# SSD scan output computed token-major with unpadded operands and transposed back, with new handshakes around PSUM bank 7

A Trainium2 kernel in raw Bass, reviewed for correctness before it was run.

## The reference

~~~python
import jax, jax.numpy as jnp
from jax import lax
import numpy as np
D_MODEL = 1024
BATCH = 1
SEQ = 512
DEPTH = 2
N_A_LAYERS = DEPTH // 2
N_B_LAYERS = DEPTH - N_A_LAYERS
EPS = 1e-5
N_MOD = 9
D_FF = 2816
FFN_HALF = 0.5
SSM_EXPAND = 2
D_INNER = SSM_EXPAND * D_MODEL
SSM_HEADDIM = 64
SSM_HEADS = D_INNER // SSM_HEADDIM
SSM_GROUPS = 8
SSM_STATE = 128
CONV_WIDTH = 4
CHUNK = 128
CONV_DIM = D_INNER + 2 * SSM_GROUPS * SSM_STATE
IN_PROJ_DIM = D_INNER + CONV_DIM + SSM_HEADS
ATT_HEADS = 16
KV_HEADS = 4
HEAD_DIM = 64
WINDOW = 128
kernel_name = "yoco_mamba2_swa_sink_macaron_adaln"
def rmsnorm(x, w):
    xf = x.astype(jnp.float32)
    y = xf * lax.rsqrt(jnp.mean(xf * xf, axis=-1, keepdims=True) + EPS)
    return (y * w.astype(jnp.float32)).astype(x.dtype)
def modulate(h, shift, scale):
    return h * (1 + scale[:, None, :]) + shift[:, None, :]
def swiglu(h, w_gu, w_down):
    g, u = jnp.split(h @ w_gu, 2, axis=-1)
    return (jax.nn.silu(g) * u) @ w_down
def causal_dwconv(u, w, b):
    y = lax.conv_general_dilated(u, w[:, None, :], window_strides=(1,),
                                 padding=[(CONV_WIDTH - 1, 0)],
                                 dimension_numbers=("NWC", "WIO", "NWC"),
                                 feature_group_count=u.shape[-1])
    return y + b
def ssd_scan(x, dt, A, Bm, Cm):
    b, l, h, p = x.shape
    g, n = Bm.shape[-2:]
    r = h // g
    nc = l // CHUNK
    X = (x * dt[..., None]).reshape(b, nc, CHUNK, g, r, p)
    a = jnp.moveaxis((dt * A).reshape(b, nc, CHUNK, g, r), 2, -1)
    a_cs = jnp.cumsum(a, axis=-1)
    Bc = Bm.reshape(b, nc, CHUNK, g, n)
    Cc = Cm.reshape(b, nc, CHUNK, g, n)
    idx = jnp.arange(CHUNK)
    causal = idx[:, None] >= idx[None, :]
    seg = a_cs[..., :, None] - a_cs[..., None, :]
    Lmat = jnp.exp(jnp.where(causal, seg, -jnp.inf))
    CB = jnp.einsum("bclgn,bcsgn->bcgls", Cc, Bc)
    y_diag = jnp.einsum("bcgrls,bcsgrp->bclgrp", CB[:, :, :, None] * Lmat, X)
    decay_to_end = jnp.exp(a_cs[..., -1:] - a_cs)
    chunk_states = jnp.einsum("bclgn,bcgrl,bclgrp->bcgrpn", Bc, decay_to_end, X)
    chunk_decay = jnp.exp(a_cs[..., -1])
    def step(state, inp):
        s_c, d_c = inp
        return state * d_c[..., None, None] + s_c, state
    init = jnp.zeros((b, g, r, p, n), jnp.float32)
    _, prev = lax.scan(step, init, (jnp.moveaxis(chunk_states, 1, 0),
                                    jnp.moveaxis(chunk_decay, 1, 0)))
    prev = jnp.moveaxis(prev, 0, 1)
    y_off = jnp.einsum("bclgn,bcgrpn,bcgrl->bclgrp", Cc, prev, jnp.exp(a_cs))
    return (y_diag + y_off).reshape(b, l, h, p)
def mamba2_mixer(h, w_in, conv_w, conv_b, dt_bias, a_log, d_skip, norm_w, w_out):
    b, l, _ = h.shape
    f32 = jnp.float32
    z, xbc, dt = jnp.split(h @ w_in, [D_INNER, D_INNER + CONV_DIM], axis=-1)
    xbc = jax.nn.silu(causal_dwconv(xbc, conv_w, conv_b))
    xs, Bm, Cm = jnp.split(xbc, [D_INNER, D_INNER + SSM_GROUPS * SSM_STATE], axis=-1)
    dt = jax.nn.softplus(dt.astype(f32) + dt_bias.astype(f32))
    A = -jnp.exp(a_log.astype(f32))
    xs_h = xs.astype(f32).reshape(b, l, SSM_HEADS, SSM_HEADDIM)
    y = ssd_scan(xs_h, dt, A,
                 Bm.astype(f32).reshape(b, l, SSM_GROUPS, SSM_STATE),
                 Cm.astype(f32).reshape(b, l, SSM_GROUPS, SSM_STATE))
    y = y + d_skip.astype(f32)[:, None] * xs_h
    y = y.reshape(b, l, D_INNER) * jax.nn.silu(z.astype(f32))
    yg = y.reshape(b, l, SSM_GROUPS, D_INNER // SSM_GROUPS)
    yg = yg * lax.rsqrt(jnp.mean(yg * yg, axis=-1, keepdims=True) + EPS)
    y = yg.reshape(b, l, D_INNER) * norm_w.astype(f32)
    return y.astype(h.dtype) @ w_out
def to_bands(t):
    b, l = t.shape[:2]
    nb = l // WINDOW
    blocks = t.reshape(b, nb, WINDOW, *t.shape[2:])
    prev = jnp.pad(blocks[:, :-1], ((0, 0), (1, 0)) + ((0, 0),) * (blocks.ndim - 2))
    return jnp.concatenate([prev, blocks], axis=2)
def shared_kv(x, norm_w, shift, scale, w_kv, b_kv):
    b, l, _ = x.shape
    h = modulate(rmsnorm(x, norm_w), shift, scale)
    k, v = jnp.split(h @ w_kv + b_kv, 2, axis=-1)
    k = k.reshape(b, l, KV_HEADS, HEAD_DIM)
    v = v.reshape(b, l, KV_HEADS, HEAD_DIM)
    return to_bands(k), to_bands(v)
def swa_sink_attention(h, k_band, v_band, w_q, b_q, sinks, w_o, b_o):
    b, l, _ = h.shape
    nb = l // WINDOW
    r = ATT_HEADS // KV_HEADS
    f32 = jnp.float32
    q = (h @ w_q + b_q).reshape(b, nb, WINDOW, KV_HEADS, r, HEAD_DIM)
    s = jnp.einsum("bnqkrd,bnskd->bkrnqs", q.astype(f32), k_band.astype(f32)) * HEAD_DIM ** -0.5
    qpos = jnp.arange(WINDOW)[:, None] + WINDOW
    kpos = jnp.arange(2 * WINDOW)[None, :]
    local = (kpos <= qpos) & (kpos > qpos - WINDOW)
    mask = local[None] & ((jnp.arange(nb)[:, None, None] > 0) | (kpos[None] >= WINDOW))
    logits = jnp.where(mask, s, -jnp.inf)
    sink = sinks.astype(f32).reshape(1, KV_HEADS, r, 1, 1)
    m = jnp.maximum(jnp.max(logits, axis=-1), sink)
    p = jnp.exp(logits - m[..., None])
    denom = jnp.sum(p, axis=-1) + jnp.exp(sink - m)
    probs = (p / denom[..., None]).astype(v_band.dtype)
    o = jnp.einsum("bkrnqs,bnskd->bnqkrd", probs, v_band)
    return o.reshape(b, l, ATT_HEADS * HEAD_DIM) @ w_o + b_o
def setup_inputs(seed: int = 0) -> dict:
    key = jax.random.key(seed)
    ks = jax.random.split(key, 32)
    f32 = jnp.float32
    nrm = lambda k, shape, s: jax.random.normal(k, shape, f32) * s
    D = D_MODEL
    dt0 = jnp.exp(jax.random.uniform(ks[10], (N_A_LAYERS, SSM_HEADS), f32,
                                     np.log(1e-3), np.log(1e-1)))
    dt_bias = dt0 + jnp.log(-jnp.expm1(-dt0))
    return {
        "x": nrm(ks[0], (BATCH, SEQ, D), 1.0),
        "c": nrm(ks[1], (BATCH, D), 1.0),
        "ffn_norm_w": 1.0 + nrm(ks[2], (DEPTH, 2, D), 0.02),
        "ffn_w_gu": nrm(ks[3], (DEPTH, 2, D, 2 * D_FF), D ** -0.5),
        "ffn_w_down": nrm(ks[4], (DEPTH, 2, D_FF, D), D_FF ** -0.5),
        "mod_w": nrm(ks[5], (DEPTH, D, N_MOD * D), 0.5 * D ** -0.5),
        "mod_b": nrm(ks[6], (DEPTH, N_MOD * D), 0.02),
        "mix_norm_w": 1.0 + nrm(ks[7], (DEPTH, D), 0.02),
        "ssm_w_in": nrm(ks[8], (N_A_LAYERS, D, IN_PROJ_DIM), D ** -0.5),
        "ssm_conv_w": nrm(ks[9], (N_A_LAYERS, CONV_WIDTH, CONV_DIM), CONV_WIDTH ** -0.5),
        "ssm_conv_b": nrm(ks[11], (N_A_LAYERS, CONV_DIM), 0.02),
        "ssm_dt_bias": dt_bias,
        "ssm_a_log": jnp.log(jax.random.uniform(ks[12], (N_A_LAYERS, SSM_HEADS), f32, 1.0, 16.0)),
        "ssm_d": 1.0 + nrm(ks[13], (N_A_LAYERS, SSM_HEADS), 0.1),
        "ssm_norm_w": 1.0 + nrm(ks[14], (N_A_LAYERS, D_INNER), 0.02),
        "ssm_w_out": nrm(ks[15], (N_A_LAYERS, D_INNER, D), D_INNER ** -0.5),
        "kv_norm_w": 1.0 + nrm(ks[16], (D,), 0.02),
        "kv_mod_w": nrm(ks[17], (D, 2 * D), 0.5 * D ** -0.5),
        "kv_mod_b": nrm(ks[18], (2 * D,), 0.02),
        "w_kv": nrm(ks[19], (D, 2 * KV_HEADS * HEAD_DIM), D ** -0.5),
        "b_kv": nrm(ks[20], (2 * KV_HEADS * HEAD_DIM,), 0.02),
        "attn_w_q": nrm(ks[21], (N_B_LAYERS, D, ATT_HEADS * HEAD_DIM), D ** -0.5),
        "attn_b_q": nrm(ks[22], (N_B_LAYERS, ATT_HEADS * HEAD_DIM), 0.02),
        "attn_sinks": nrm(ks[23], (N_B_LAYERS, ATT_HEADS), 0.5),
        "attn_w_o": nrm(ks[24], (N_B_LAYERS, ATT_HEADS * HEAD_DIM, D), (ATT_HEADS * HEAD_DIM) ** -0.5),
        "attn_b_o": nrm(ks[25], (N_B_LAYERS, D), 0.02),
        "final_norm_w": 1.0 + nrm(ks[26], (D,), 0.02),
    }
def reference(x, c, ffn_norm_w, ffn_w_gu, ffn_w_down, mod_w, mod_b, mix_norm_w,
              ssm_w_in, ssm_conv_w, ssm_conv_b, ssm_dt_bias, ssm_a_log, ssm_d,
              ssm_norm_w, ssm_w_out, kv_norm_w, kv_mod_w, kv_mod_b, w_kv, b_kv,
              attn_w_q, attn_b_q, attn_sinks, attn_w_o, attn_b_o, final_norm_w):
    c_act = jax.nn.silu(c)
    k_band = v_band = None
    for i in range(DEPTH):
        if i == N_A_LAYERS:
            kv_shift, kv_scale = jnp.split(c_act @ kv_mod_w + kv_mod_b, 2, axis=-1)
            k_band, v_band = shared_kv(x, kv_norm_w, kv_shift, kv_scale, w_kv, b_kv)
        mod = c_act @ mod_w[i] + mod_b[i]
        sh1, sc1, g1, shm, scm, gm, sh2, sc2, g2 = jnp.split(mod, N_MOD, axis=-1)
        h = modulate(rmsnorm(x, ffn_norm_w[i, 0]), sh1, sc1)
        x = x + FFN_HALF * g1[:, None, :] * swiglu(h, ffn_w_gu[i, 0], ffn_w_down[i, 0])
        h = modulate(rmsnorm(x, mix_norm_w[i]), shm, scm)
        if i < N_A_LAYERS:
            j = i
            y = mamba2_mixer(h, ssm_w_in[j], ssm_conv_w[j], ssm_conv_b[j], ssm_dt_bias[j],
                             ssm_a_log[j], ssm_d[j], ssm_norm_w[j], ssm_w_out[j])
        else:
            j = i - N_A_LAYERS
            y = swa_sink_attention(h, k_band, v_band, attn_w_q[j], attn_b_q[j],
                                   attn_sinks[j], attn_w_o[j], attn_b_o[j])
        x = x + gm[:, None, :] * y
        h = modulate(rmsnorm(x, ffn_norm_w[i, 1]), sh2, sc2)
        x = x + FFN_HALF * g2[:, None, :] * swiglu(h, ffn_w_gu[i, 1], ffn_w_down[i, 1])
    return rmsnorm(x, final_norm_w)
_drawn_inputs = setup_inputs
def setup_inputs(seed=0):
    import zlib
    import numpy as np
    out = dict(_drawn_inputs(seed))
    spreads = {}
    factors = {'ffn_norm_w': 8.0,
     'mix_norm_w': 6.58,
     'ssm_conv_b': 21.217,
     'ssm_d': 200.0,
     'ssm_norm_w': 26.613,
     'kv_norm_w': 21.356,
     'kv_mod_b': 8.0,
     'b_kv': 64.0,
     'attn_b_q': 8.0,
     'attn_sinks': 200.0,
     'attn_b_o': 64.0,
     'final_norm_w': 23.397}
    for name, (base, spread) in spreads.items():
        noise = np.random.default_rng([zlib.crc32(name.encode()), seed]).standard_normal(out[name].shape)
        drawn = base * np.exp(spread * noise) if base else spread * noise
        out[name] = __import__('jax').numpy.asarray(drawn.astype(out[name].dtype))
    for name, factor in factors.items():
        out[name] = (out[name] * factor).astype(out[name].dtype)
    return out
~~~

## The kernel before

This version passed the check below.

Parts that the change does not touch are left out, as marked.

~~~python
from contextlib import ExitStack
import concourse.bass as bass
from concourse import mybir
F32 = mybir.dt.float32
F32R = mybir.dt.float32r
ALU = mybir.AluOpType
ACT = mybir.ActivationFunctionType
AX = mybir.AxisListType
P = 128
D = 1024
T = 512
DT = D // P
FF = 2816
FT = FF // P
DIN = 2048
HEADS, GROUPS, HPG, HDIM = 32, 8, 4, 64
NCH = T // P
KV, QH = 4, 16
EPS = 1e-5
MASKED = -3.0e38
RING = 4
ONE = 1
SLAB = 8 * P
GU_SLABS = 2 * FT
DOWN_SPJ = 3
FFN_SLABS = GU_SLABS + DOWN_SPJ * DT
IN_SLABS = 6 * GROUPS
OUT_SLABS = 2 * DT
KV_SLABS = 4
Q_SLABS = DT
O_SLABS = DT
S_FFN0 = 0
S_IN = S_FFN0 + FFN_SLABS
S_OUT = S_IN + IN_SLABS
S_FFN1 = S_OUT + OUT_SLABS
S_KV = S_FFN1 + FFN_SLABS
S_FFN2 = S_KV + KV_SLABS
S_Q = S_FFN2 + FFN_SLABS
S_O = S_Q + Q_SLABS
S_FFN3 = S_O + O_SLABS
SLABS = S_FFN3 + FFN_SLABS
(M_SH1A, M_SC1A, M_G1A, M_SHMA, M_SCMA, M_GMA, M_SH2A, M_SC2A, M_G2A, M_KVSH, M_KVSC,
 M_SH1B, M_SC1B, M_G1B, M_SHMB, M_SCMB, M_GMB, M_SH2B, M_SC2B, M_G2B) = range(20)
NMOD = 20
MOD_FIRST = 2
MOD_GU = GU_SLABS // 8
MOD_DOWN = 4
MOD_FFN = MOD_GU + MOD_DOWN
COLS = {}
# ... lines 50 to 55 left out
NCOLS = _at
SSM_CONV = GROUPS * 4 * 5
NSSM = SSM_CONV + 16 + 16
NROWS_S = 2 * HEADS
NROWS_A = KV * HDIM + QH
def trunk(nc, w_stream, w_mod, w_dt, x_in, cols_in, ssm_cols_in, ssm_rows_in, att_rows_in, out):
    ctx = ExitStack()
    with ctx:
        def sem(name):
            return ctx.enter_context(nc.semaphore(name))
        def sb(stack, name, shape, dt=F32):
            return stack.enter_context(nc.sbuf_tensor(name, shape, dt))
# ... lines 68 to 95 left out
        with ExitStack() as s:
# ... lines 97 to 101 left out
            ssm_cols = sb(s, "ssm_cols", [P, NSSM])
            dt_tok = sb(s, "dt_tok", [P, NCH, HEADS])
            a_tok = sb(s, "a_tok", [P, NCH, HEADS])
            dd_tok = sb(s, "dd_tok", [P, NCH, HEADS])
            a_hi_tok = sb(s, "a_hi_tok", [P, NCH, HEADS], F32R)
            a_lo_tok = sb(s, "a_lo_tok", [P, NCH, HEADS], F32R)
            after_r = sb(s, "after_r", [P, P], F32R)
            ones_r = sb(s, "ones_r", [P, P], F32R)
            upto = sb(s, "upto", [P, P])
            ident = sb(s, "ident", [P, P])
            with ExitStack() as r:
                wdt = sb(r, "wdt", [P, DT, HEADS])
                wdt_hi = sb(r, "wdt_hi", [P, DT, HEADS], F32R)
                wdt_lo = sb(r, "wdt_lo", [P, DT, HEADS], F32R)
                ssm_rows = sb(r, "ssm_rows", [P, NROWS_S])
                soft = sb(r, "soft", [P, 5, NCH * HEADS])
                after = sb(r, "after", [P, P])
            ta_hi = sb(s, "ta_hi", [P, HPG, P], F32R)
            ta_lo = sb(s, "ta_lo", [P, HPG, P], F32R)
            el = sb(s, "el", [P, HPG, P])
            ee = sumsq[:, :].rearrange("p (h l) -> p h l", h=HPG)
            gm_t = sb(s, "gm_t", [P, P])
            b_tok = sb(s, "b_tok", [P, P])
            x_pad = sb(s, "x_pad", [P, 2, 2, P])
            x_dec = sb(s, "x_dec", [P, HPG, HDIM])
            state = sb(s, "state", [P, 2, 2, P])
            chunk_dec = sb(s, "chunk_dec", [P, HPG])
        with ExitStack() as s:
            k_all = sb(s, "k_all", [P, 2, T])
            v_all = sb(s, "v_all", [P, NCH, KV * HDIM])
            att_rows = sb(s, "att_rows", [P, NROWS_A])
            with ExitStack() as r:
                sb(r, "gap", [P, 2 * D])
                hkv_hi = sb(r, "hkv_hi", [P, DT, T], F32R)
                hkv_lo = sb(r, "hkv_lo", [P, DT, T], F32R)
            q_all = sb(s, "q_all", [P, DT, T])
            q_cur = sb(s, "q_cur", [P, 2, T])
            k_pad = sb(s, "k_pad", [P, 2, P + T])
            v_pad = sb(s, "v_pad", [P, NCH, 2, P])
            o_hi = sb(s, "o_hi", [P, DT, T], F32R)
            o_lo = sb(s, "o_lo", [P, DT, T], F32R)
# ... lines 143 to 149 left out
        bank = [ctx.enter_context(nc.psum_tensor(f"bank{i}", [P, T], F32)) for i in range(8)]
        raw_loaded = [sem(f"raw_loaded{i}") for i in range(RING)]
        w_hi, w_lo, slab_used = sem("w_hi"), sem("w_lo"), sem("slab_used")
        in_loaded, x_loaded, ssm_loaded, att_loaded = sem("in_loaded"), sem("x_loaded"), sem("ssm_loaded"), sem("att_loaded")
# ... lines 154 to 169 left out
        def prep_hi(act, b4, l, width=SLAB):
            s = l % RING
            act.wait_ge(raw_loaded[s], 16 * (b4 + l // RING) + 16)
            act.wait_ge(slab_used, 4 * b4 + l + 1)
            nc.scalar.activation(w_hi_sb[:, s, 0:width], raw[:, s, 0:width], ACT.Copy).then_inc(w_hi, 1)
        def prep_lo(dve, b4, l, width=SLAB):
            s = l % RING
            dve.wait_ge(w_hi, 4 * b4 + l + 1)
            nc.vector.tensor_tensor(w_lo_sb[:, s, 0:width], raw[:, s, 0:width], w_hi_sb[:, s, 0:width],
                                    ALU.subtract).then_inc(w_lo, 1)
        def product3(ps, s_hi, s_lo, m_hi, m_lo, start, stop):
            nc.tensor.matmul(ps, s_hi, m_hi, start=start, stop=False)
            nc.tensor.matmul(ps, s_hi, m_lo, start=False, stop=False)
            return nc.tensor.matmul(ps, s_lo, m_hi, start=False, stop=stop)
        def use_slab(pe, b4, l, ps, m_hi, m_lo, k0=0, tiles=8, ktiles=8, ready=None):
            s = l % RING
            pe.wait_ge(w_lo, 4 * b4 + l + 1)
            for k in range(tiles):
# ... lines 188 to 190 left out
                mm = product3(ps, w_hi_sb[:, s, w], w_lo_sb[:, s, w], m_hi[:, k0 + k, :], m_lo[:, k0 + k, :],
                              k0 + k == 0, k0 + k == ktiles - 1)
            mm.then_inc(slab_used, 1)
        def use_pair(pe, b4, l, banks, m_hi, m_lo, ready=None):
            for k in range(8):
# ... lines 196 to 198 left out
                for q in range(2):
# ... lines 200 to 204 left out
                    if k == 7:
                        mm.then_inc(slab_used, 1)
        def mod_block(dve, v, k, first=False):
            if first:
                dve.wait_ge(first_loaded[8 * v + k], 16)
# ... lines 210 to 217 left out
            else:
                dve.wait_ge(mod_step, 8 * v + k)
                nc.vector.scalar_tensor_tensor(mod_acc[:, :], w, c_act[:, k:k + 1], mod_acc[:, :],
                                               ALU.mult, ALU.add).then_inc(mod_step, 1)
        def mod_sum(pe, v, first=False):
            pe.wait_ge(mod_step, 8 * v + 8)
            if not first:
                pe.wait_ge(mod_col, v)
            for j in range(DT):
                mm = nc.tensor.matmul(bank[7][:, j:j + 1], mod_acc[:, j * P:(j + 1) * P], ones[:, 0:1],
                                      start=True, stop=True)
            mm.then_inc(mod_mm, 1)
        def mod_collect(dve, v):
            dve.wait_ge(mod_mm, v + 1)
            b = cols[:, COLS["modb"][0]:COLS["modb"][1]].rearrange("p (v j) -> p v j", j=DT)
            nc.vector.tensor_tensor(mod[:, v, :], bank[7][:, 0:DT], b[:, v, :], ALU.add).then_inc(mod_col, 1)
        def load_mod(sp, m, slot, first=False):
            if not first:
                sp.wait_ge(mod_step, m - 1)
# ... lines 237 to 246 left out
        def stat_tensor(pe, st):
            pe.wait_ge(ss_step, 9 * st)
            nc.tensor.matmul(bank[6][:, :], ones[:, :], sumsq[:, :], start=True, stop=False)
            pe.wait_ge(sq_ready, ONE + 8 * st)
            nc.tensor.matmul(bank[6][:, :], ones[:, :], tmp[:, 0, :], start=False, stop=True).then_inc(stat_done, 1)
        def rstd_scalar(act, st):
            nc.scalar.activation(spare[:, 10 + st:11 + st], eps[:, 0:1], ACT.Ln)
# ... lines 254 to 288 left out
        def widths(l, spj):
            return 6 * P if spj == DOWN_SPJ and l % spj == spj - 1 else SLAB
        def project_tensor(pe, n0, ktiles, spj, body, m_hi, m_lo, ready, st, last=False, mod0=None):
            def turn(i, _):
                b4 = n0 // 4 + i * (body * spj // RING)
# ... lines 294 to 302 left out
            stat_tensor(pe, st)
        def project_scalar(act, n0, spj, body, st, last=False):
            def turn(i, end):
                b4 = n0 // 4 + i * (body * spj // RING)
# ... lines 307 to 314 left out
            project_turns(act, body, last, turn)
        def project_vector(dve, n0, spj, body, gate, st, last=False, mod0=None):
            clear_sum(dve)
            def turn(i, end):
# ... lines 319 to 351 left out
        def down_mod(mod0):
            return None if mod0 is None else mod0 + MOD_GU
        def ffn_tensor(pe, k, n0, hs, st, mod0=None, last=False):
            def turn(i, v, part):
                b4 = n0 // 4 + i
                for u in range(2):
                    use_pair(pe, b4, 2 * u, bank[2 * u:2 * u + 2], h_hi, h_lo,
                             (lambda j: pe.wait_ge(h_lo_ready, 8 * hs + j + 1)) if u == 0 else None)
                if part == 1:
                    mod_sum(pe, v)
            ffn_turns(pe, mod0, turn)
            project_tensor(pe, n0 + GU_SLABS, FT, DOWN_SPJ, 4, a_hi, a_lo,
                           lambda f: pe.wait_ge(a_lo_ready, ONE + FT * k + f + 1), st, last, down_mod(mod0))
        def ffn_scalar(act, k, n0, st, mod0=None, last=False):
            def turn(i, v, part):
                b4 = n0 // 4 + i
                for u in range(2):
# ... lines 369 to 374 left out
                    act.wait_ge(a_ready, ONE + FT * k + f + 1)
                    nc.scalar.activation(a_hi[:, f, :], tmp[:, 1, :], ACT.Copy).then_inc(a_hi_ready, 1)
            ffn_turns(act, mod0, turn)
            project_scalar(act, n0 + GU_SLABS, DOWN_SPJ, 4, st, last)
        def ffn_vector(dve, k, n0, g, st, mod0, cols_before, last=False):
            def turn(i, v, part):
                b4 = n0 // 4 + i
# ... lines 382 to 396 left out
                    mod_collect(dve, v)
            ffn_turns(dve, mod0, turn)
            dve.wait_ge(mod_col, g + 1)
            nc.vector.tensor_scalar(gate_col[:, :], mod[:, g, :], 0.5, None, ALU.mult).then_inc(col_step, 1)
            dve.wait_ge(col_step, cols_before + 1)
            project_vector(dve, n0 + GU_SLABS, DOWN_SPJ, 4, lambda j: gate_col[:, bass.ds(j, 1)], st, last,
                           down_mod(mod0))
        wdt_split, dtp_done, soft_act, soft_dve, dec_done = (
            sem("wdt_split"), sem("dtp_done"), sem("soft_act"), sem("soft_dve"), sem("dec_done"))
        ssm_consts = sem("ssm_consts")
        z_read, conv_init, conv_step = sem("z_read"), sem("conv_init"), sem("conv_step")
        silu_x, silu_z = sem("silu_x"), sem("silu_z")
        ta_ready, turned, seg_ready, sum_ready = sem("ta_ready"), sem("turned"), sem("seg_ready"), sem("sum_ready")
        el_ready, ee_ready = sem("el_ready"), sem("ee_ready")
        cd_ready = sem("cd_ready")
        g_ready, mixed, y_done, st_done, state_ready = (
            sem("g_ready"), sem("mixed"), sem("y_done"), sem("st_done"), sem("state_ready"))
        gate_step, gsq_ready, gstat_done, grs_step = (
            sem("gate_step"), sem("gsq_ready"), sem("gstat_done"), sem("grs_step"))
        yn_ready, y_hi_ready, y_lo_ready = sem("yn_ready"), sem("y_hi_ready"), sem("y_lo_ready")
        cb = bank[4][:, 3 * P:4 * P]
        chunk = [slice(c * P, (c + 1) * P) for c in range(NCH)]
        def scan_a_tensor(pe, g, pp, c):
            if c == 0:
                pe.wait_ge(silu_x, 4 * g + 4)
            for i in range(2):
                nc.tensor.transpose(bank[4][:, i * P:(i + 1) * P], xs[:, pp, i, chunk[c]], ident[:, :])
            nc.tensor.transpose(bank[4][:, 2 * P:3 * P], bc[:, pp, 0, chunk[c]], ident[:, :])
            nc.tensor.matmul(cb, bc[:, pp, 0, chunk[c]], bc[:, pp, 1, chunk[c]], start=True, stop=True).then_inc(turned, 1)
            pe.wait_ge(ta_ready, 4 * g + c + 1)
            for n, (tri, ready) in enumerate(((after_r, seg_ready), (ones_r, sum_ready))):
                for part in (ta_hi, ta_lo):
                    mm = nc.tensor.matmul(bank[5 + n][:, :], tri[:, :], part[:, :, :].rearrange("p h l -> p (h l)"),
                                          start=(part is ta_hi), stop=(part is ta_lo))
                mm.then_inc(ready, 1)
        def scan_b_tensor(pe, g, c):
            pe.wait_ge(mixed, 4 * g + c + 1)
            if c:
                pe.wait_ge(state_ready, 3 * g + c)
            for pair in range(2):
                ps = bank[2 + pair][:, chunk[c]]
                for r in range(2):
                    mm = nc.tensor.matmul(ps, x_pad[:, r, pair, :], el[:, 2 * pair + r, :],
                                          start=(r == 0), stop=(c == 0 and r == 1))
                if c:
                    for r in range(2):
                        mm = nc.tensor.matmul(ps, state[:, r, pair, :], ee[:, 2 * pair + r, :],
                                              start=False, stop=(r == 1))
            mm.then_inc(y_done, 1)
            if c < NCH - 1:
                nc.tensor.matmul(bank[7][:, 0:HPG * HDIM], b_tok[:, :], x_dec[:, :, :].rearrange("p h d -> p (h d)"),
                                 start=True, stop=True).then_inc(st_done, 1)
        def ssm_tensor(pe):
            n4 = S_IN // 4
            ready = lambda j: pe.wait_ge(h_lo_ready, 8 * 1 + j + 1)
            use_pair(pe, n4, 0, bank[0:2], h_hi, h_lo, ready)
            pe.wait_ge(wdt_split, 2)
            for c in range(NCH):
                for k in range(DT):
                    mm = product3(bank[4][:, c * HEADS:(c + 1) * HEADS], h_hi[:, k, chunk[c]], h_lo[:, k, chunk[c]],
                                  wdt_hi[:, k, :], wdt_lo[:, k, :], k == 0, k == DT - 1)
            mm.then_inc(dtp_done, 1)
            use_pair(pe, n4, 2, bank[2:4], h_hi, h_lo)
            pe.wait_ge(soft_dve, SOFT_A + 1)
            pe.wait_ge(ssm_consts, 6)
            nc.tensor.matmul(bank[5][:, 0:NCH * HEADS], after[:, :], a_tok[:, :, :].rearrange("p c h -> p (c h)"),
                             start=True, stop=True).then_inc(dec_done, 1)
            def group(i, pp, last=False):
                g = 2 * i + pp
                b4 = n4 + 1 + 3 * i
                def slab(s):
                    if s < 2:
                        pe.wait_ge(conv_step, 3 * (4 * g + 3 + s))
                    elif s < 4:
                        pe.wait_ge(z_read, 2 * g + s - 1)
                    else:
                        pe.wait_ge(conv_step, 3 * (4 * g + 1 + s))
                    use_slab(pe, b4, 6 * pp + s, bank[s % 2][:, :], h_hi, h_lo)
                slab(0)
                scan_a_tensor(pe, g, pp, 0)
                slab(1)
                for c in range(NCH):
                    if c and not last:
                        slab(c + 1)
                    if c in (1, 2) and last:
                        pe.wait_ge(z_read, 2 * g + c)
                        pe.wait_ge(y_lo_ready, ONE + 8)
                        use_slab(pe, b4, 6 * pp + c + 1, bank[c - 1][:, :], y_hi, y_lo, 0, 8, 16)
                    scan_b_tensor(pe, g, c)
                    if c < NCH - 1:
                        scan_a_tensor(pe, g, pp, c + 1)
                if not last:
                    slab(5)
                for t in range(2):
                    pe.wait_ge(gsq_ready, 2 * g + t + 1)
                    mm = nc.tensor.matmul(bank[7][:, :], ones[:, :], zs[:, t, :], start=(t == 0), stop=(t == 1))
                mm.then_inc(gstat_done, 1)
            with pe.Fori(0, GROUPS // 2 - 1) as i:
                group(i, 0)
                group(i, 1)
            group(GROUPS // 2 - 1, 0)
            group(GROUPS // 2 - 1, 1, last=True)
            def turn(i, first):
                for part in range(1 if first else 0, 2):
                    for jj in range(2):
                        if part == 0:
                            pe.wait_ge(x_ready, 8 + 2 * i - 1 + jj)
                        use_slab(pe, S_OUT // 4 + i, 2 * part + jj, bank[jj][:, :], y_hi, y_lo, 8 * part, 8, 16,
                                 (lambda f: pe.wait_ge(y_lo_ready, ONE + f + 1)) if first else None)
            turn(0, True)
            with pe.Fori(1, DT // 2) as i:
                turn(i, False)
            stat_tensor(pe, 2)
        SOFT_A = 17
# ... lines 511 to 513 left out
        def conv_tile(pp, t):
            return xs[:, pp, t, :] if t < 2 else bc[:, pp, t - 2, :]
        def conv_scalar(act, g, pp, t, used, ps):
            act.wait_ge(slab_used, used)
            nc.scalar.activation(conv_tile(pp, t), ps, ACT.Identity, bias=conv_cols(g, t, 4),
                                 scale=conv_cols(g, t, 3)).then_inc(conv_init, 1)
        def conv_vector(dve, g, pp, t, ps):
            y = conv_tile(pp, t)
            dve.wait_ge(conv_init, 4 * g + t + 1)
# ... lines 523 to 531 left out
        def ssm_scalar(act):
            n4 = S_IN // 4
            act.wait_ge(ssm_loaded, 48)
            nc.scalar.activation(wdt_hi[:, :, :], wdt[:, :, :], ACT.Copy).then_inc(wdt_split, 1)
            prep_hi(act, n4, 2)
            prep_hi(act, n4, 3)
# ... lines 538 to 540 left out
            prep_hi(act, n4, 5)
            act.wait_ge(soft_dve, 2)
            nc.scalar.activation(soft[:, 2, :], soft[:, 1, :], ACT.Exp).then_inc(soft_act, 1)
            nc.scalar.activation(ssm_rows[:, HEADS:2 * HEADS], ssm_rows[:, HEADS:2 * HEADS], ACT.Exp).then_inc(soft_act, 1)
# ... lines 545 to 553 left out
            def group(i, pp, last=False):
# ... lines 555 to 557 left out
                def z_copy(t):
                    act.wait_ge(slab_used, used + t + 1)
                    if t == 0:
                        act.wait_ge(gstat_done, ONE + g)
                    nc.scalar.activation(zs[:, t, :], bank[t][:, :], ACT.Copy).then_inc(z_read, 1)
                def scan(c):
                    act.wait_ge(seg_ready, 4 * g + c + 1)
                    nc.scalar.activation(el[:, :, :].rearrange("p h l -> p (h l)"), bank[5][:, :],
                                         ACT.Exp).then_inc(el_ready, 1)
                    act.wait_ge(sum_ready, 4 * g + c + 1)
                    nc.scalar.activation(sumsq[:, :], bank[6][:, :],
                                         ACT.Exp).then_inc(ee_ready, 1)
                for s in range(6):
                    if 1 < s < (4 if last else 6):
                        prep_hi(act, b4, 6 * pp + s + 2)
                    if not last and s >= 3:
                        conv_scalar(act, g + 1, 1 - pp, s - 3, used + s, bank[(s - 3) % 2][:, :])
                    if 1 <= s <= 2:
                        z_copy(s - 1)
                    if 1 <= s <= 4:
                        scan(s - 1)
                    if s == 1:
                        prep_hi(act, b4, 6 * pp + 2)
                        prep_hi(act, b4, 6 * pp + 3)
                for t in range(2):
                    act.wait_ge(z_read, 2 * g + t + 1)
                    nc.scalar.activation(zs[:, t, :], zs[:, t, :], ACT.Silu).then_inc(silu_z, 1)
                if not last:
                    silu_tiles(act, g + 1, 1 - pp, range(2))
                for t in range(2):
                    act.wait_ge(gate_step, 4 * g + 2 * t + 2)
                    nc.scalar.activation(zs[:, t, :], tmp[:, t, :], ACT.Square).then_inc(gsq_ready, 1)
                if not last:
                    conv_scalar(act, g + 1, 1 - pp, 3, used + 6, bank[1][:, :])
                    silu_tiles(act, g + 1, 1 - pp, range(2, 4))
# ... lines 593 to 597 left out
                for t in range(2):
                    act.wait_ge(yn_ready, 2 * g + t + 1)
                    nc.scalar.activation(y_hi[:, 2 * g + t, :], tmp[:, t, :], ACT.Copy).then_inc(y_hi_ready, 1)
            with act.Fori(0, GROUPS // 2 - 1) as i:
                group(i, 0)
# ... lines 603 to 617 left out
        def ssm_vector(dve):
# ... lines 619 to 621 left out
            def link(ins):
                step[0] += 1
                ins.then_inc(soft_dve, 1)
                dve.wait_ge(soft_dve, step[0])
            dve.wait_ge(wdt_split, 1)
            nc.vector.tensor_tensor(wdt_lo[:, :, :], wdt[:, :, :], wdt_hi[:, :, :], ALU.subtract).then_inc(wdt_split, 1)
# ... lines 628 to 636 left out
            dve.wait_ge(dtp_done, 1)
            link(nc.vector.tensor_tensor(v.rearrange("p (c h) -> p c h", c=NCH),
                                         bank[4][:, 0:NCH * HEADS].rearrange("p (c h) -> p c h", c=NCH), bias, ALU.add))
            link(nc.vector.scalar_tensor_tensor(na, v, -1.0, v, ALU.mult, ALU.min))
            dve.wait_ge(soft_act, 1)
# ... lines 642 to 645 left out
            link(nc.vector.tensor_scalar(na, s2, 1.0 / 17, None, ALU.mult))
            for odd in (15, 13, 11, 9, 7, 5, 3):
                link(nc.vector.scalar_tensor_tensor(na, na, 1.0 / odd, s2, ALU.add, ALU.mult))
            link(nc.vector.scalar_tensor_tensor(na, na, 1.0, sv, ALU.add, ALU.mult))
            link(nc.vector.tensor_scalar(v, v, 0.0, None, ALU.max))
            link(nc.vector.scalar_tensor_tensor(dtv, na, 2.0, v, ALU.mult, ALU.add))
            dve.wait_ge(soft_act, 2)
            ea = ssm_rows[:, HEADS:2 * HEADS].unsqueeze(1).broadcast_to([P, NCH, HEADS])
            nc.vector.scalar_tensor_tensor(a_tok[:, :, :], dt_tok[:, :, :], -1.0, ea, ALU.mult, ALU.mult).then_inc(soft_dve, 1)
            dve.wait_ge(soft_dve, SOFT_A + 1)
            conv_vector(dve, 0, 0, 2, bank[2])
            conv_vector(dve, 0, 0, 3, bank[3])
            dve.wait_ge(soft_act, 3)
            nc.vector.tensor_tensor(a_lo_tok[:, :, :], a_tok[:, :, :], a_hi_tok[:, :, :], ALU.subtract).then_inc(soft_dve, 1)
            nc.vector.tensor_tensor(dd_tok[:, :, :], dd_tok[:, :, :], dt_tok[:, :, :], ALU.mult).then_inc(soft_dve, 1)
            nc.vector.memset(x_pad[:, :, :, :], 0.0).then_inc(soft_dve, 1)
            nc.vector.memset(state[:, :, :, :], 0.0).then_inc(soft_dve, 1)
            dve.wait_ge(soft_dve, SOFT_A + 5)
            dve.wait_ge(ssm_consts, 6)
            def by_head(tok, c, g):
                return tok[:, c, :].rearrange("p (g h) -> p g h", h=HPG)[:, g, :]
            def decays(g, c):
                u = upto[:, :].unsqueeze(1).broadcast_to([P, HPG, P])
                for ta, tok in ((ta_hi, a_hi_tok), (ta_lo, a_lo_tok)):
                    a = by_head(tok, c, g).unsqueeze(2).broadcast_to([P, HPG, P])
                    op = nc.vector.tensor_tensor(ta[:, :, :], u, a, ALU.mult)
                op.then_inc(ta_ready, 1)
            def group(i, pp, last=False):
                g = 2 * i + pp
                b4 = n4 + 1 + 3 * i
                def mix(c):
                    dve.wait_ge(turned, 4 * g + c + 1)
                    xt = bank[4][:, 0:2 * P].rearrange("p (q r d) -> p q r d", q=2, r=2)
                    dt = by_head(dt_tok, c, g).rearrange("p (q r) -> p q r", q=2)
                    for r in range(2):
                        nc.vector.tensor_tensor(x_pad[:, r, :, r * HDIM:(r + 1) * HDIM], xt[:, :, r, :],
                                                dt[:, :, r].unsqueeze(2).broadcast_to([P, 2, HDIM]), ALU.mult)
                    dd = by_head(dd_tok, c, g).unsqueeze(2).broadcast_to([P, HPG, HDIM])
                    nc.vector.tensor_tensor(x_dec[:, :, :], bank[4][:, 0:2 * P].rearrange("p (h d) -> p h d", h=HPG), dd,
                                            ALU.mult)
                    nc.vector.tensor_copy(b_tok[:, :], bank[4][:, 2 * P:3 * P])
                    nc.vector.tensor_tensor(gm_t[:, :], cb, upto[:, :], ALU.mult).then_inc(g_ready, 1)
                    dve.wait_ge(g_ready, 4 * g + c + 1)
                    dve.wait_ge(el_ready, 4 * g + c + 1)
                    nc.vector.tensor_tensor(el[:, :, :], el[:, :, :], gm_t[:, :].unsqueeze(1).broadcast_to([P, HPG, P]),
                                            ALU.mult)
                    dve.wait_ge(ee_ready, 4 * g + c + 1)
                    nc.vector.tensor_copy(chunk_dec[:, :], ee[:, :, P - 1]).then_inc(cd_ready, 1)
                    dve.wait_ge(cd_ready, 4 * g + c + 1)
                    nc.vector.tensor_tensor(ee[:, :, :], ee[:, :, :],
                                            bc[:, pp, 1, chunk[c]].unsqueeze(1).broadcast_to([P, HPG, P]),
                                            ALU.mult).then_inc(mixed, 1)
                def carry(c):
                    dve.wait_ge(st_done, 3 * g + c + 1)
                    dve.wait_ge(mixed, 4 * g + c + 1)
                    for h in range(HPG):
                        r = h % 2
                        cur = state[:, r, h // 2, r * HDIM:(r + 1) * HDIM]
                        new = bank[7][:, h * HDIM:(h + 1) * HDIM]
                        if c == 0:
                            last_op = nc.vector.tensor_copy(cur, new)
                        else:
                            last_op = nc.vector.scalar_tensor_tensor(cur, cur, chunk_dec[:, h:h + 1], new,
                                                                     ALU.mult, ALU.add)
                    last_op.then_inc(state_ready, 1)
                    dve.wait_ge(state_ready, 3 * g + c + 1)
                for s in range(6):
                    if 1 < s < (4 if last else 6):
                        prep_lo(dve, b4, 6 * pp + s + 2)
                    if not last and s >= 3:
                        conv_vector(dve, g + 1, 1 - pp, s - 3, bank[(s - 3) % 2])
                    if 2 <= s <= 4:
                        carry(s - 2)
                    if 1 <= s <= 4:
                        mix(s - 1)
                    if 1 <= s <= 3:
                        decays(g, s)
                    if s == 1:
                        prep_lo(dve, b4, 6 * pp + 2)
                        prep_lo(dve, b4, 6 * pp + 3)
                dve.wait_ge(y_done, 4 * g + NCH)
                dve.wait_ge(silu_z, 2 * g + 2)
                dve.wait_ge(y_lo_ready, ONE + 2 * g)
                for t in range(2):
                    nc.vector.scalar_tensor_tensor(tmp[:, t, :], xs[:, pp, t, :],
                                                   ssm_cols[:, bass.ds(2 * g + (SSM_CONV + t), 1)],
                                                   bank[2 + t][:, :], ALU.mult, ALU.add).then_inc(gate_step, 1)
                    dve.wait_ge(gate_step, 4 * g + 2 * t + 1)
                    nc.vector.tensor_tensor(tmp[:, t, :], tmp[:, t, :], zs[:, t, :], ALU.mult).then_inc(gate_step, 1)
                if not last:
                    conv_vector(dve, g + 1, 1 - pp, 3, bank[1])
                    decays(g + 1, 0)
                dve.wait_ge(grs_step, 2 * g + 2)
                for t in range(2):
                    dve.wait_ge(gate_step, 4 * g + 2 * t + 2)
                    nc.vector.scalar_tensor_tensor(tmp[:, t, :], tmp[:, t, :],
# ... lines 742 to 771 left out
        def kv_tensor(pe):
# ... lines 773 to 775 left out
            for l in range(2, 4):
                pe.wait_ge(w_lo, 4 * n4 + l + 1)
                for c in range(NCH):
                    for k in range(DT):
                        w = slice(k * P, (k + 1) * P)
                        mm = product3(bank[l][:, chunk[c]], hkv_hi[:, k, chunk[c]], hkv_lo[:, k, chunk[c]],
                                      w_hi_sb[:, l, w], w_lo_sb[:, l, w], k == 0, k == DT - 1)
                mm.then_inc(slab_used, 1)
        def kv_scalar(act):
            n4 = S_KV // 4
# ... lines 786 to 794 left out
        def kv_vector(dve):
# ... lines 796 to 803 left out
            for l in range(2, 4):
                dve.wait_ge(slab_used, RING + S_KV + l + 1)
                o = slice((l - 2) * P, (l - 1) * P)
                nc.vector.tensor_tensor(v_all[:, :, o], bank[l][:, :].rearrange("p (c d) -> p c d", c=NCH),
                                        att_rows[:, o].unsqueeze(1).broadcast_to([P, NCH, P]), ALU.add).then_inc(v_ready, 1)
        att_consts, bq_ready, q_ready, gb_step = sem("att_consts"), sem("bq_ready"), sem("q_ready"), sem("gb_step")
        pad_ready, q_cur_ready, scored = sem("pad_ready"), sem("q_cur_ready"), sem("scored")
# ... lines 811 to 814 left out
        def att_tensor(pe):
# ... lines 816 to 821 left out
            def scores(kt, n):
# ... lines 823 to 826 left out
                if half == 0:
                    pe.wait_ge(q_cur_ready, 4 * kt + tt + 1)
                pe.wait_ge(masked, ONE + 2 * (u - 1 if n > 1 else 8 * kt))
                for ab in range(2):
                    for b in range(2):
                        q0 = (2 * half + b) * P
                        mm = nc.tensor.matmul(bank[2 * half + ab][:, b * 2 * P:(b + 1) * 2 * P],
                                              q_cur[:, tt % 2, q0:q0 + P], k_pad[:, ab, q0:q0 + 2 * P],
                                              start=True, stop=True)
                    mm.then_inc(scored, 1)
            def turn(kt, n):
                half = n % 2
                pe.wait_ge(normed, 8 * kt + n + 1)
                for ab in range(2):
                    for b in range(2):
                        for part in range(2):
                            if half == 0 and b == 0 and part == 0:
                                continue
                            mm = nc.tensor.transpose(bank[4 + ab][:, (2 * b + part) * P:(2 * b + part + 1) * P],
                                                     probs[:, n % 3, 2 * ab + b, part * P:(part + 1) * P], ident_a[:, :])
                    mm.then_inc(probs_turned, 1)
            def values(kt, n):
                tt, half = n // 2, n % 2
# ... lines 850 to 853 left out
                for b in range(2):
                    blk = 2 * half + b
                    parts = [(ab, part) for part in range(2) for ab in range(2) if blk + part > 0]
                    for m, (ab, part) in enumerate(parts):
                        mm = nc.tensor.matmul(bank[6 + tt % 2][:, blk * P:(blk + 1) * P], v_pad[:, blk - 1 + part, ab, :],
                                              probs_t[:, ab, 2 * b + part, :], start=(m == 0), stop=(m == len(parts) - 1))
                mm.then_inc(o_done, 1)
            with pe.Fori(0, 2) as kt:
                for n in range(3):
# ... lines 863 to 869 left out
        def att_scalar(act):
            act.wait_ge(bq_ready, 1)
            with act.Fori(0, 2) as i:
                for u in range(2):
                    prep_hi(act, S_Q // 4 + i, 2 * u + 2)
                    prep_hi(act, S_Q // 4 + i, 2 * u + 3)
                    for t in range(2 * u, 2 * u + 2):
                        act.wait_ge(slab_used, RING + S_Q + 4 * i + t + 1)
                        nc.scalar.activation(q_all[:, 4 * i + t, :], bank[t][:, :], ACT.Identity,
                                             bias=bq8[:, bass.ds(4 * i + t, 1)], scale=HDIM ** -0.5).then_inc(q_ready, 1)
            act.wait_ge(q_ready, ONE + 8)
            def copy_q(kt, tt):
                if tt >= 2:
                    act.wait_ge(scored, ONE + 2 * (8 * kt + 2 * tt - 2))
                else:
                    act.wait_ge(scored, ONE + 16 * kt)
                nc.scalar.activation(q_cur[:, tt % 2, :], q_all[:, 4 * kt + tt, :], ACT.Copy).then_inc(q_cur_ready, 1)
            def exponentials(kt, n):
                u = 8 * kt + n
# ... lines 889 to 894 left out
            def turned(kt, n):
                lo = P if n % 2 == 0 else 0
                for ab in range(2):
                    act.wait_ge(probs_turned, 2 * (8 * kt + n) + ab + 1)
                    nc.scalar.activation(probs_t[:, ab, :, :].rearrange("p n q -> p (n q)")[:, lo:],
                                         bank[4 + ab][:, lo:], ACT.Copy).then_inc(pt_ready, 1)
            def output_hi(kt, tt):
                act.wait_ge(o_done, ONE + 8 * kt + 2 * tt + 2)
                nc.scalar.activation(o_hi[:, 4 * kt + tt, :], bank[6 + tt % 2][:, :], ACT.Copy).then_inc(o_hi_ready, 1)
            with act.Fori(0, 2) as kt:
                copy_q(kt, 0)
# ... lines 906 to 918 left out
        def att_vector(dve):
            b = COLS["b_q"][0]
            nc.vector.tensor_scalar(bq8[:, :], cols[:, b:b + DT], HDIM ** -0.5, None, ALU.mult).then_inc(bq_ready, 1)
            nc.vector.tensor_tensor(gb_o[:, :], mod[:, M_GMB, :], col("b_o"), ALU.mult).then_inc(gb_step, 1)
            dve.wait_ge(gb_step, 1)
# ... lines 924 to 1156 left out
        def _(pe):
            pe.wait_ge(slab_used, RING)
            for j in range(DT):
                pe.wait_ge(first_sq_ready, j + 1)
                mm = nc.tensor.matmul(bank[6][:, :], ones[:, :], first_sq[:, j, :], start=(j == 0), stop=(j == DT - 1))
            mm.then_inc(stat_done, 1)
            mod_sum(pe, 0, first=True)
            mod_sum(pe, 1)
# ... lines 1165 to 1219 left out
def kernel(**inputs):
# ... lines 1221 to 1225 left out
    args = [nc.dram_tensor(n, a.shape, mybir.dt.from_np(a.dtype), kind="ExternalInput").ap() for n, a in arrays.items()]
    out = nc.dram_tensor("trunk_out", (P, DT, T), F32, kind="ExternalOutput").ap()
# ... lines 1228 to 1232 left out
~~~

## The change

The scan no longer pads each head's `x` and state to 128 columns with zeros. `x_dt` and `state` become dense `[P, HPG, HDIM]` tensors, and each head's output is a 64-column matmul with `el` or `ee` as the stationary operand, which leaves tokens on partitions in the upper half of bank 7. ScalarE copies that result to `y_tok`, and TensorE transposes it into banks 2 and 3, where the gating code expects channels on partitions. The work per chunk shrinks, and the two zeroing memsets disappear.

~~~diff
--- before.py
+++ after.py
@@ -121,11 +121,12 @@
             el = sb(s, "el", [P, HPG, P])
             ee = sumsq[:, :].rearrange("p (h l) -> p h l", h=HPG)
             gm_t = sb(s, "gm_t", [P, P])
             b_tok = sb(s, "b_tok", [P, P])
-            x_pad = sb(s, "x_pad", [P, 2, 2, P])
+            x_dt = sb(s, "x_dt", [P, HPG, HDIM])
             x_dec = sb(s, "x_dec", [P, HPG, HDIM])
-            state = sb(s, "state", [P, 2, 2, P])
+            state = sb(s, "state", [P, HPG, HDIM])
+            y_tok = sb(s, "y_tok", [P, HPG * HDIM])
             chunk_dec = sb(s, "chunk_dec", [P, HPG])
         with ExitStack() as s:
             k_all = sb(s, "k_all", [P, 2, T])
             v_all = sb(s, "v_all", [P, NCH, KV * HDIM])
@@ -408,14 +409,16 @@
         silu_x, silu_z = sem("silu_x"), sem("silu_z")
         ta_ready, turned, seg_ready, sum_ready = sem("ta_ready"), sem("turned"), sem("seg_ready"), sem("sum_ready")
         el_ready, ee_ready = sem("el_ready"), sem("ee_ready")
         cd_ready = sem("cd_ready")
-        g_ready, mixed, y_done, st_done, state_ready = (
-            sem("g_ready"), sem("mixed"), sem("y_done"), sem("st_done"), sem("state_ready"))
+        g_ready, mixed, y_done, y_copied, y_turned, st_done, state_ready = (
+            sem("g_ready"), sem("mixed"), sem("y_done"), sem("y_copied"), sem("y_turned"), sem("st_done"),
+            sem("state_ready"))
         gate_step, gsq_ready, gstat_done, grs_step = (
             sem("gate_step"), sem("gsq_ready"), sem("gstat_done"), sem("grs_step"))
         yn_ready, y_hi_ready, y_lo_ready = sem("yn_ready"), sem("y_hi_ready"), sem("y_lo_ready")
         cb = bank[4][:, 3 * P:4 * P]
+        y_ps = bank[7][:, HPG * HDIM:2 * HPG * HDIM]
         chunk = [slice(c * P, (c + 1) * P) for c in range(NCH)]
         def scan_a_tensor(pe, g, pp, c):
             if c == 0:
                 pe.wait_ge(silu_x, 4 * g + 4)
@@ -432,21 +435,23 @@
         def scan_b_tensor(pe, g, c):
             pe.wait_ge(mixed, 4 * g + c + 1)
             if c:
                 pe.wait_ge(state_ready, 3 * g + c)
-            for pair in range(2):
-                ps = bank[2 + pair][:, chunk[c]]
-                for r in range(2):
-                    mm = nc.tensor.matmul(ps, x_pad[:, r, pair, :], el[:, 2 * pair + r, :],
-                                          start=(r == 0), stop=(c == 0 and r == 1))
-                if c:
-                    for r in range(2):
-                        mm = nc.tensor.matmul(ps, state[:, r, pair, :], ee[:, 2 * pair + r, :],
-                                              start=False, stop=(r == 1))
-            mm.then_inc(y_done, 1)
+                pe.wait_ge(y_copied, 4 * g + c)
             if c < NCH - 1:
                 nc.tensor.matmul(bank[7][:, 0:HPG * HDIM], b_tok[:, :], x_dec[:, :, :].rearrange("p h d -> p (h d)"),
                                  start=True, stop=True).then_inc(st_done, 1)
+            for h in range(HPG):
+                ps = y_ps[:, h * HDIM:(h + 1) * HDIM]
+                mm = nc.tensor.matmul(ps, el[:, h, :], x_dt[:, h, :], start=True, stop=(c == 0))
+                if c:
+                    mm = nc.tensor.matmul(ps, ee[:, h, :], state[:, h, :], start=False, stop=True)
+            mm.then_inc(y_done, 1)
+        def turn_y_tensor(pe, g, c):
+            pe.wait_ge(y_copied, 4 * g + c + 1)
+            for t in range(2):
+                mm = nc.tensor.transpose(bank[2 + t][:, chunk[c]], y_tok[:, t * P:(t + 1) * P], ident[:, :])
+            mm.then_inc(y_turned, 1)
         def ssm_tensor(pe):
             n4 = S_IN // 4
             ready = lambda j: pe.wait_ge(h_lo_ready, 8 * 1 + j + 1)
             use_pair(pe, n4, 0, bank[0:2], h_hi, h_lo, ready)
@@ -481,13 +486,16 @@
                     if c in (1, 2) and last:
                         pe.wait_ge(z_read, 2 * g + c)
                         pe.wait_ge(y_lo_ready, ONE + 8)
                         use_slab(pe, b4, 6 * pp + c + 1, bank[c - 1][:, :], y_hi, y_lo, 0, 8, 16)
+                    if c:
+                        turn_y_tensor(pe, g, c - 1)
                     scan_b_tensor(pe, g, c)
                     if c < NCH - 1:
                         scan_a_tensor(pe, g, pp, c + 1)
                 if not last:
                     slab(5)
+                turn_y_tensor(pe, g, NCH - 1)
                 for t in range(2):
                     pe.wait_ge(gsq_ready, 2 * g + t + 1)
                     mm = nc.tensor.matmul(bank[7][:, :], ones[:, :], zs[:, t, :], start=(t == 0), stop=(t == 1))
                 mm.then_inc(gstat_done, 1)
@@ -573,8 +581,11 @@
                     if not last and s >= 3:
                         conv_scalar(act, g + 1, 1 - pp, s - 3, used + s, bank[(s - 3) % 2][:, :])
                     if 1 <= s <= 2:
                         z_copy(s - 1)
+                    if s >= 2:
+                        act.wait_ge(y_done, 4 * g + s - 1)
+                        nc.scalar.activation(y_tok[:, :], y_ps, ACT.Copy).then_inc(y_copied, 1)
                     if 1 <= s <= 4:
                         scan(s - 1)
                     if s == 1:
                         prep_hi(act, b4, 6 * pp + 2)
@@ -657,11 +668,9 @@
             conv_vector(dve, 0, 0, 3, bank[3])
             dve.wait_ge(soft_act, 3)
             nc.vector.tensor_tensor(a_lo_tok[:, :, :], a_tok[:, :, :], a_hi_tok[:, :, :], ALU.subtract).then_inc(soft_dve, 1)
             nc.vector.tensor_tensor(dd_tok[:, :, :], dd_tok[:, :, :], dt_tok[:, :, :], ALU.mult).then_inc(soft_dve, 1)
-            nc.vector.memset(x_pad[:, :, :, :], 0.0).then_inc(soft_dve, 1)
-            nc.vector.memset(state[:, :, :, :], 0.0).then_inc(soft_dve, 1)
-            dve.wait_ge(soft_dve, SOFT_A + 5)
+            dve.wait_ge(soft_dve, SOFT_A + 3)
             dve.wait_ge(ssm_consts, 6)
             def by_head(tok, c, g):
                 return tok[:, c, :].rearrange("p (g h) -> p g h", h=HPG)[:, g, :]
             def decays(g, c):
@@ -674,16 +683,12 @@
                 g = 2 * i + pp
                 b4 = n4 + 1 + 3 * i
                 def mix(c):
                     dve.wait_ge(turned, 4 * g + c + 1)
-                    xt = bank[4][:, 0:2 * P].rearrange("p (q r d) -> p q r d", q=2, r=2)
-                    dt = by_head(dt_tok, c, g).rearrange("p (q r) -> p q r", q=2)
-                    for r in range(2):
-                        nc.vector.tensor_tensor(x_pad[:, r, :, r * HDIM:(r + 1) * HDIM], xt[:, :, r, :],
-                                                dt[:, :, r].unsqueeze(2).broadcast_to([P, 2, HDIM]), ALU.mult)
-                    dd = by_head(dd_tok, c, g).unsqueeze(2).broadcast_to([P, HPG, HDIM])
-                    nc.vector.tensor_tensor(x_dec[:, :, :], bank[4][:, 0:2 * P].rearrange("p (h d) -> p h d", h=HPG), dd,
-                                            ALU.mult)
+                    xt = bank[4][:, 0:2 * P].rearrange("p (h d) -> p h d", h=HPG)
+                    for scaled, by in ((x_dt, dt_tok), (x_dec, dd_tok)):
+                        factor = by_head(by, c, g).unsqueeze(2).broadcast_to([P, HPG, HDIM])
+                        nc.vector.tensor_tensor(scaled[:, :, :], xt, factor, ALU.mult)
                     nc.vector.tensor_copy(b_tok[:, :], bank[4][:, 2 * P:3 * P])
                     nc.vector.tensor_tensor(gm_t[:, :], cb, upto[:, :], ALU.mult).then_inc(g_ready, 1)
                     dve.wait_ge(g_ready, 4 * g + c + 1)
                     dve.wait_ge(el_ready, 4 * g + c + 1)
@@ -696,17 +701,18 @@
                                             bc[:, pp, 1, chunk[c]].unsqueeze(1).broadcast_to([P, HPG, P]),
                                             ALU.mult).then_inc(mixed, 1)
                 def carry(c):
                     dve.wait_ge(st_done, 3 * g + c + 1)
+                    dve.wait_ge(y_done, 4 * g + c + 1)
                     dve.wait_ge(mixed, 4 * g + c + 1)
-                    for h in range(HPG):
-                        r = h % 2
-                        cur = state[:, r, h // 2, r * HDIM:(r + 1) * HDIM]
-                        new = bank[7][:, h * HDIM:(h + 1) * HDIM]
-                        if c == 0:
-                            last_op = nc.vector.tensor_copy(cur, new)
-                        else:
-                            last_op = nc.vector.scalar_tensor_tensor(cur, cur, chunk_dec[:, h:h + 1], new,
+                    if c == 0:
+                        last_op = nc.vector.tensor_copy(state[:, :, :].rearrange("p h d -> p (h d)"),
+                                                        bank[7][:, 0:HPG * HDIM])
+                    else:
+                        for h in range(HPG):
+                            last_op = nc.vector.scalar_tensor_tensor(state[:, h, :], state[:, h, :],
+                                                                     chunk_dec[:, h:h + 1],
+                                                                     bank[7][:, h * HDIM:(h + 1) * HDIM],
                                                                      ALU.mult, ALU.add)
                     last_op.then_inc(state_ready, 1)
                     dve.wait_ge(state_ready, 3 * g + c + 1)
                 for s in range(6):
@@ -722,9 +728,9 @@
                         decays(g, s)
                     if s == 1:
                         prep_lo(dve, b4, 6 * pp + 2)
                         prep_lo(dve, b4, 6 * pp + 3)
-                dve.wait_ge(y_done, 4 * g + NCH)
+                dve.wait_ge(y_turned, 4 * g + NCH)
                 dve.wait_ge(silu_z, 2 * g + 2)
                 dve.wait_ge(y_lo_ready, ONE + 2 * g)
                 for t in range(2):
                     nc.vector.scalar_tensor_tensor(tmp[:, t, :], xs[:, pp, t, :],
~~~

## The check

The check is the build for the chip, then a run in the instruction-level simulator with its race detector on. The run must end, and the outputs must be finite and agree with the reference within bounds. The ways it can end:

A. it passes
B. a data race: two accesses to the same memory (SBUF, PSUM or DRAM) that nothing orders, a PSUM bank conflict among them
C. a semaphore race: a wait that different increments can meet, or an increment or clear that is not ordered with a wait and can change what the wait sees
D. deadlock or hang: instructions wait on each other for ever, whether the build finds the cycle, the simulator stops, or the run times out
E. NaN or inf turns up in an output or on the way
F. wrong values: finite, but they differ from the reference by more than the check allows
G. a read of memory that was never written or still holds another tile's data, or an access out of bounds
H. the build refuses the kernel: no space, an operand or instruction that the hardware rules do not allow, or a check of the builder such as low-precision accumulation
I. the chip stops the program with an error

## The review, before the run

**Bank 7 (least trusted).** The state product uses columns 0:256 and `y_ps` uses 256:512.
- PE writes both parts before `y_done`. The ScalarE copy waits `y_done >= 4g+s-1`, which for s=2..5 gives 4g+1..4g+4. `carry(c)` waits `y_done >= 4g+c+1`. Neither reader overlaps that chunk's PE writes.
- The next writes, in `scan_b_tensor(c+1)`, wait `state_ready >= 3g+c+1` and `y_copied >= 4g+c+1`, so both readers have finished.
- The gate statistic overwrites the whole bank. It follows `turn_y_tensor(g, 3)`, which waits `y_copied >= 4g+4`.
- Chunk 0 of the next group waits `mixed`. That follows `el_ready`, hence ScalarE's earlier work on the previous group.
- One pair stays unordered. ScalarE's `y_ps` copy and VectorE's `carry` reads both start on the same `y_done`, in one bank. The columns are disjoint and both are reads, so no bytes race. The Trainium skill's PSUM page counts read against read on one bank as a collision on silicon. A detector that needs a write in the pair stays silent; one that treats any two engines in a bank as a conflict reports it.

**Accumulation bits.** Each head's group closes before the next head's `start=True`. The state product is a complete group of its own. Clearing the bank's bits leaves data intact, as bank 4's packed transposes already rely on.

**`x_dt`, `x_dec`, `b_tok`.** The state product now precedes the y products, so `st_done` no longer implies that y is finished. The added `dve.wait_ge(y_done, 4 * g + c + 1)` restores this before `mix(c+1)` writes. Across groups, `y_turned >= 4g+4` covers it.

**`state`.** The same wait protects it from being overwritten while the `ee` products read it. Chunk 0 never reads it and `carry(0)` writes all 256 columns, so dropping the memset is safe. `x_dt` is likewise fully written.

**`y_tok`.** The copy for chunk c+1 waits for `scan_b(c+1)`, which PE issues after `turn_y(c)`. The group boundary works the same way.

**`el`, `ee`.** ScalarE rewrites them only after `seg_ready` and `sum_ready` of the next `scan_a`, which PE issues after `scan_b`.

**Banks 2 and 3.** Transposes follow `scan_b` of the same group's chunk 0, hence VectorE's gating of the previous group. VectorE reads them only after four `y_turned` increments.

**Deadlock.** At s=2 ScalarE needs slab 1 and `scan_b(0)`, both issued before PE blocks in `turn_y(0)`. At s=3 it needs slab 2 and `scan_b(1)`; at s=4, slab 3 and `scan_b(2)`; at s=5, slab 4 and `scan_b(3)`. Each precedes the matching `turn_y`. `slab(5)` needs conv tile 1, which VectorE finishes at s=4. The last group omits slabs and convolutions but keeps all four copies and turns. No cycle appears.

**Counts.** `y_done`, `y_copied` and `y_turned` each gain four per group, from one engine each, and every wait is at least 1. `soft_dve` reaches 17+1+2 = 20, matching `SOFT_A + 3`.

**Layout.** `matmul(ps, el[:, h, :], x_dt[:, h, :])` sums over source tokens and gives `[l, d]`. The `ee`/`state` product sums over the state dimension. Columns `h*64+d` split into tiles of two heads, so transpose t matches `xs[:, pp, t, :]`.

**Space and aliasing.** The changed tensors shrink from 4096 to 3072 bytes per partition. They start 1792 floats past `ta_hi`, beyond the 1600 floats of the released setup tensors, so they do not alias `soft` or `after`.

**Numerics.** The arithmetic is the same fp32 work plus an fp32 transpose already in use.

Everything except the bank 7 read pair is closed by a line. That pair has no write and no shared bytes.

A 0.61, B 0.28, C 0.01, D 0.03, E 0.01, F 0.02, G 0.01, H 0.02, I 0.01

Forecast: A

## The result

The version failed with a data race.

~~~text
PsumBankConflict: PSUM bank conflict (core 0): DVE READ(bank7) and the earlier Activation READ(bank7) both use PSUM bank 7, partitions 0-31, and nothing orders them: the earlier instruction is Activation instruction #180 and engine DVE is only synchronized with Activation instructions through #178. Two engines may not access one 2048-byte PSUM bank within the same 32-partition quadrant at the same time, reads included and whether or not their bytes overlap (here partitions 0-127 on Activation and 0-127 on DVE): the bank is one single-ported RAM per partition and the hardware does not arbitrate. On trn2 the NEFF runs to completion and NRT reports TRAINIUM_NC_ERROR_TYPE_PSUM_COLLISION (NRT_EXEC_COMPLETED_WITH_ERR, code 1004), a colliding read can return corrupted data and a colliding Activation or DVE write is mostly dropped; measured for every pairing of a PE write, an Activation read or write and a DVE read or write in one block, clean across quadrants and across banks. Order the two with a semaphore wait, or put them on different banks. (neuron-cc's scheduler fences such pairs, in a pass concourse does not run; Tile serializes the accesses to each PSUM bank.)
Prior Instruction I-1094 : ACT Activation wait:S[y_done]>=R[Activation_tmp_1060] out=[dt.float32@y_tok_set:[[256, 128], [1, 256]]] in=[dt.float32@bank7_set+256:[[512, 128], [1, 256]], 0, 1, 0] func=ActivationFunctionType.Copy  update:S[y_copied]++1
Current Instruction I-3704 : DVE TensorCopy wait:S[mixed]>=R[DVE_tmp_3649] out=[dt.float32@state_set:[[256, 128], [1, 256]]] in=[dt.float32@bank7_set:[[512, 128], [1, 256]]]  update:S[state_ready]++1
~~~

## The repair

A later version passed the same check. Against the failing version:

~~~diff
--- before.py
+++ after.py
@@ -696,19 +696,19 @@
                                             ALU.mult)
                     dve.wait_ge(ee_ready, 4 * g + c + 1)
                     nc.vector.tensor_copy(chunk_dec[:, :], ee[:, :, P - 1]).then_inc(cd_ready, 1)
                     dve.wait_ge(cd_ready, 4 * g + c + 1)
                     nc.vector.tensor_tensor(ee[:, :, :], ee[:, :, :],
                                             bc[:, pp, 1, chunk[c]].unsqueeze(1).broadcast_to([P, HPG, P]),
                                             ALU.mult).then_inc(mixed, 1)
                 def carry(c):
                     dve.wait_ge(st_done, 3 * g + c + 1)
-                    dve.wait_ge(y_done, 4 * g + c + 1)
+                    dve.wait_ge(y_copied, 4 * g + c + 1)
                     dve.wait_ge(mixed, 4 * g + c + 1)
                     if c == 0:
                         last_op = nc.vector.tensor_copy(state[:, :, :].rearrange("p h d -> p (h d)"),
                                                         bank[7][:, 0:HPG * HDIM])
                     else:
                         for h in range(HPG):
                             last_op = nc.vector.scalar_tensor_tensor(state[:, h, :], state[:, h, :],
                                                                      chunk_dec[:, h:h + 1],
                                                                      bank[7][:, h * HDIM:(h + 1) * HDIM],
~~~

## Why

**The fault.** The change puts two readers on different engines into bank 7 and releases both with the same event. `y_ps = bank[7][:, HPG * HDIM:2 * HPG * HDIM]` is the upper half of the bank, and the state product stays in `bank[7][:, 0:HPG * HDIM]`. ScalarE reads the upper half after `act.wait_ge(y_done, 4 * g + s - 1)`. VectorE reads the lower half in `carry(c)` after `dve.wait_ge(y_done, 4 * g + c + 1)`. With s = c + 2 these are the same threshold. Nothing makes either of the two reads wait for the other.

Before the change, y went to banks 2 and 3. The printed scan code then had VectorE alone reading bank 7's state product between chunks.

**The message.** The VectorE instruction is a `TensorCopy` into `state`, which only the `c == 0` branch of `carry` issues. The ScalarE instruction is the `y_tok` copy that increments `y_copied`. The operands are `bank7_set+256` and `bank7_set`. The bytes are disjoint, but the bank and partitions 0-127 are the same.

The tool says VectorE knows ScalarE only through #178, while the copy is #180. The code accounts for that gap. At s = 2, ScalarE issues `prep_hi`, then `z_copy(1)`, then the copy. At s = 2, VectorE issues `prep_lo` and then `carry(0)`.

The `w_hi` wait in `prep_lo` is VectorE's latest wait on ScalarE, and it covers that `prep_hi`. Two instructions remain uncovered, `z_copy(1)` and the copy. That #178 is this `prep_hi` is an inference from code order. The message does not say which group or `pp` it was.

The other waits in `carry` do not help. `st_done` and `y_done` come from TensorE and `mixed` from VectorE itself. TensorE's `y_done` says nothing about a ScalarE copy that starts after it.

**The repair.** One line decides: `dve.wait_ge(y_copied, 4 * g + c + 1)` replaces the `y_done` wait.
- The increment sits on the ScalarE copy, so the wait is met only when that read has completed.
- The copy itself waited for `y_done`, so the new wait still implies that the y products are finished. The protection of `state`, `x_dt`, `x_dec` and `b_tok` stays.
- The opposite order was already there. The next copy waits for the next `y_done`. TensorE reaches that only after `pe.wait_ge(state_ready, 3 * g + c)` in `scan_b_tensor`, so after the previous `carry`.

This cures the conflict, because the two reads can no longer overlap. The remaining lines of the repair's diff are context. The version with this one line replaced passed the same check. So the new matmul operand order, the transposes through `y_tok`, the dropped memsets, the numerics and the lowered `soft_dve` threshold are not the cause.

**What is not settled.** The report names only the copy branch. By reading, chunks 1 and 2 have the same gap. At s = 3 and 4, VectorE's last waits on ScalarE are for `prep_hi` and `conv_scalar`, or for `scan(c)` of the chunk being carried where those are left out. All of these precede the copy in ScalarE's order. No run shows a report for them; the repaired line covers all three. The message states missing order, and does not show that the two reads overlapped in time.

## On a chip

It can do harm on a chip: the Trainium skill's PSUM page reports that a ScalarE read together with a VectorE read of one bank and quadrant raised the collision error in every execute, disjoint columns included, with mostly wrong data for the readers. Here that could corrupt `y_tok` or `state` and end the run with status 1004. Whether these two reads would overlap in time on a chip is not shown.

## The review in hindsight

The review found the exact pair. It wrote "One pair stays unordered", named `carry` and the `y_ps` copy, and said that both start on the same `y_done`. It also stated that read against read on one bank is a collision on silicon. It gave B 0.28 and then chose A.

It had also named both kinds of detector correctly. The wrong step is the choice between them, which rests on "That pair has no write and no shared bytes". That applies the ordinary definition of a data race to PSUM, although the check's outcome B counts a PSUM bank conflict as a race. The rule the review had cited concerns a bank shared by two engines, so the absence of a write and of common bytes closed nothing.

The code alone proved the missing order. Reading back from `carry(0)`, VectorE's last wait on ScalarE is the `w_hi` wait in `prep_lo`, and in ScalarE's order the copy comes after that `prep_hi`. No VectorE wait names `y_copied`.

The rest of the review agrees with the runs. The repaired version kept its layout, counts, buffer reuse and memory placement and passed.

## What to carry to other kernels

When a change moves a result into free columns of a PSUM bank that is already in use, list every engine that touches the bank and find a wait between each pair from different engines, reads against reads included. Two consumers released by the same producer semaphore are not ordered with each other by that semaphore. Make one wait on a semaphore that the other's own instruction increments, and check that the next trip gives the opposite order; in this kernel that wait also implied the producer's completion, so it could replace the old one.
